# A change to a kernel

A Trainium2 kernel in Tile. Each change is traced through the code before it is run; then its result is given, and at the end why.

## The inputs

From the reference program:

~~~python
D_MODEL = 1024
BATCH = 1
SEQ = 2048
DEPTH = 2
CHUNK = 64
MIX_WIDTH = D_MODEL
ATT_HEADS = 8
ATT_HEAD_DIM = 64
ATT_WIDTH = ATT_HEADS * ATT_HEAD_DIM
LEFT_CHUNKS = 8
BAND = (LEFT_CHUNKS + 1) * CHUNK
REL_CLIP = 256
RET_HEADS = 4
RET_HEAD_DIM = 128
RET_WIDTH = RET_HEADS * RET_HEAD_DIM
SPLIT_WIDTHS = (ATT_WIDTH, ATT_WIDTH, ATT_WIDTH, ATT_WIDTH,
                RET_WIDTH, RET_WIDTH, RET_WIDTH, RET_WIDTH)
IN_WIDTH = sum(SPLIT_WIDTHS)
EPS = 1e-6
ROPE_BASE = 10000.0
NEG_INF = -1e30
kernel_name = "hybrid_chunked_attn_retention"
_drawn_inputs = setup_inputs
def setup_inputs(seed: int = 0) -> dict:
    key = jax.random.key(seed)
    kx, kg, ki, ko, kb, kf = jax.random.split(key, 6)
    x = jax.random.normal(kx, (BATCH, SEQ, D_MODEL), jnp.float32)
    positions = jnp.arange(SEQ, dtype=jnp.int32)
    norm_gain = 1.0 + 0.02 * jax.random.normal(kg, (DEPTH, D_MODEL), jnp.float32)
    w_in = jax.random.normal(ki, (DEPTH, D_MODEL, IN_WIDTH), jnp.float32) * D_MODEL ** -0.5
    w_out = jax.random.normal(ko, (DEPTH, MIX_WIDTH, D_MODEL), jnp.float32) * MIX_WIDTH ** -0.5
    rel_bias = 0.1 * jax.random.normal(kb, (DEPTH, ATT_HEADS, 2 * REL_CLIP + 1), jnp.float32)
    final_gain = 1.0 + 0.02 * jax.random.normal(kf, (D_MODEL,), jnp.float32)
    return {"x": x, "positions": positions, "norm_gain": norm_gain, "w_in": w_in,
            "w_out": w_out, "rel_bias": rel_bias, "final_gain": final_gain}
def setup_inputs(seed=0):
    import zlib
    import numpy as np
    out = dict(_drawn_inputs(seed))
    spreads = {}
    factors = {'rel_bias': 8.0, 'final_gain': 2.703}
    for name, (base, spread) in spreads.items():
        noise = np.random.default_rng([zlib.crc32(name.encode()), seed]).standard_normal(out[name].shape)
        drawn = base * np.exp(spread * noise) if base else spread * noise
        out[name] = __import__('jax').numpy.asarray(drawn.astype(out[name].dtype))
    for name, factor in factors.items():
        out[name] = (out[name] * factor).astype(out[name].dtype)
    return out
~~~

## The kernel

This version passes the check below. Parts that the changes do not touch are left out, as marked.

~~~python
from contextlib import ExitStack
import concourse.bass as bass
import concourse.tile as tile
from concourse import mybir
from concourse.masks import make_identity
from concourse._compat import with_exitstack
F16 = mybir.dt.float16
BF16 = mybir.dt.bfloat16
F32 = mybir.dt.float32
I32 = mybir.dt.int32
AF = mybir.ActivationFunctionType
ALU = mybir.AluOpType
AX = mybir.AxisListType
PSUM = bass.MemoryType.PSUM
DRAM = bass.MemoryType.DRAM
P = 128
EPS = 1e-6
SQRT_HALF_PI = 1.5707963267948966
RELW = 767
NEG = -1e20
@with_exitstack
def hybrid_trunk(ctx: ExitStack, tc: tile.TileContext, x, pos, gain, w_in, w_out, rel, fgain,
                 invf, dmask, dcol, out):
    nc = tc.nc
    SEQ, D = x.shape
    DEPTH = w_in.shape[0]
    KT = D // P
    NT = SEQ // P
    NS = SEQ // 512
    NSW = 4
    act, dve, pool, pe, sp = nc.scalar, nc.vector, nc.gpsimd, nc.tensor, nc.sync
    cp = ctx.enter_context(tc.tile_pool(name="cp", bufs=1))
    b1 = ctx.enter_context(tc.tile_pool(name="b1", bufs=1))
    b2 = ctx.enter_context(tc.tile_pool(name="b2", bufs=2))
    b3 = ctx.enter_context(tc.tile_pool(name="b3", bufs=3))
    hp = ctx.enter_context(tc.tile_pool(name="hp", bufs=NS))
    w4 = ctx.enter_context(tc.tile_pool(name="w4", bufs=5))
    gp = ctx.enter_context(tc.tile_pool(name="gp", bufs=5))
    dp = ctx.enter_context(tc.tile_pool(name="dp", bufs=1, space=DRAM))
    psD = ctx.enter_context(tc.tile_pool(name="psD", bufs=2, space=PSUM))
    psS = ctx.enter_context(tc.tile_pool(name="psS", bufs=1, space=PSUM))
    psR = ctx.enter_context(tc.tile_pool(name="psR", bufs=2, space=PSUM))
    warm = cp.tile([P, 1], F32, tag="warm", name="warm")
    pool.memset(warm, 0.0)
    act.activation(warm, warm, AF.Exp)
    ones = cp.tile([P, P], BF16, tag="ones", name="ones")
    pool.memset(ones, 1.0)
    ident = cp.tile([P, P], F32, tag="ident", name="ident")
    make_identity(nc, ident)
    mhalf = cp.tile([P, 1], F32, tag="mhalf", name="mhalf")
    pool.memset(mhalf, -0.5)
    gsb = cp.tile([P, DEPTH * KT], F32, tag="gsb", name="gsb")
    invf_sb = cp.tile([P, 1], F32, tag="invf", name="invf_sb")
    msk = cp.tile([P, 4, P], F32, tag="msk", name="msk")
    dcs = cp.tile([P, 12], F32, tag="dcs", name="dcs")
    y_d = [dp.tile([P, D], F32, tag=f"y_d{t}", name=f"y_d{t}") for t in range(NT)]
    x_d = [dp.tile([P, D], F32, tag=f"x_d{t}", name=f"x_d{t}") for t in range(NT)]
    tab_d = [dp.tile([2, P, 512], F32, tag=f"tab{n}", name=f"tab{n}") for n in range(NS)]
    TWO_PI = 6.283185307179586
    P1 = TWO_PI * 4096.0
    PA, PB, PC, PD = 25600.0, 134.0, 1.921875, 84.0 / 16384.0
    PE_ = P1 - PA - PB - PC - PD
    QA = 6.28125
    QB = round((TWO_PI - QA) * 2.0 ** 21) / 2.0 ** 21
    QC = TWO_PI - QA - QB
    MAGIC = 12582912.0
    PI_CL = 3.14159250259399414
    def tables(n):
        T = n
        pi = b1.tile([P, 256], I32, tag="raw", name=f"pi{n}")
        for hf in range(2):
            o = n * 512 + hf * 256
            sp.dma_start(pi[hf * 64:(hf + 1) * 64, :], pos[None, o:o + 256].to_broadcast([64, 256]))
        wk = w4.tile([P, 4, 256], F32, tag="w4", name=f"rtw{T}")
        ang, k, r, k2 = (wk[:, i, :] for i in range(4))
        dve.tensor_copy(ang, pi)
        dve.tensor_scalar(ang, ang, invf_sb[:, 0:1], None, op0=ALU.mult)
        def rnd(dst, src, mul):
            dve.tensor_scalar(dst, src, mul, MAGIC, op0=ALU.mult, op1=ALU.add)
            dve.tensor_scalar(dst, dst, -MAGIC, None, op0=ALU.add)
        def sub(dst, kk, c):
            dve.scalar_tensor_tensor(out=dst, in0=kk, scalar=-c, in1=dst, op0=ALU.mult, op1=ALU.add)
        rnd(k, ang, 1.0 / P1)
        for c in (PA, PB, PC):
            sub(ang, k, c)
        yield
        dve.scalar_tensor_tensor(out=r, in0=k, scalar=-(PD + PE_), in1=ang, op0=ALU.mult, op1=ALU.add)
        rnd(k2, r, 1.0 / TWO_PI)
        sub(ang, k2, QA)
        sub(ang, k, PD)
        sub(ang, k2, QB)
        sub(ang, k, PE_)
        sub(ang, k2, QC)
        yield
        dve.tensor_scalar(ang, ang, PI_CL, -PI_CL, op0=ALU.min, op1=ALU.max)
        dve.tensor_scalar(k, ang, SQRT_HALF_PI, -TWO_PI, op0=ALU.is_gt, op1=ALU.mult)
        dve.scalar_tensor_tensor(out=k, in0=ang, scalar=SQRT_HALF_PI, in1=k, op0=ALU.add, op1=ALU.add)
        dve.tensor_scalar(k, k, PI_CL, -PI_CL, op0=ALU.min, op1=ALU.max)
        act.activation(r, ang, AF.Sin)
        act.activation(k2, k, AF.Sin)
        dve.tensor_scalar(ang, r, -1.0, None, op0=ALU.mult)
        yield
        for hf in range(2):
            sl = slice(hf * 64, hf * 64 + 64)
            cs = slice(hf * 256, hf * 256 + 256)
            sp.dma_start(tab_d[n][0, 0:64, cs], k2[sl, :])
            sp.dma_start(tab_d[n][0, 64:128, cs], k2[sl, :])
            sp.dma_start(tab_d[n][1, 0:64, cs], ang[sl, :])
            sp.dma_start(tab_d[n][1, 64:128, cs], r[sl, :])
        tab_done[0] = True
        yield
    def pow2_scale(mx, lo, nm):
        e = b2.tile([P, 1], I32, tag="p2e", name=f"e{nm}")
        s = b2.tile([P, 1], I32, tag="p2s", name=f"s{nm}", bufs=8)
        i = b2.tile([P, 1], I32, tag="p2i", name=f"i{nm}", bufs=24)
# ... lines 116 to 121 left out
    def mul_cols(tag, a, b, c, nm, bufs=4):
        t_ = b2.tile([P, 1], F32, tag=tag, name=f"{tag}{nm}", bufs=bufs)
        if b is None:
            pool.tensor_scalar(t_, a, c, None, op0=ALU.mult)
        else:
            pool.tensor_scalar(t_, a, c, None, op0=ALU.mult)
            pool.tensor_tensor(t_, t_, b, op=ALU.mult)
        return t_
    hT = {}
    def rms(xt, scale, nm, on_dve=False):
        sq = w4.tile([P, D], F32, tag="w4", name=f"sq{nm}")
        ss = b2.tile([P, 1], F32, tag="ss", name=f"ss{nm}")
        if on_dve:
            dve.tensor_tensor_reduce(out=sq, in0=xt, in1=xt, scale=1.0, scalar=0.0, op0=ALU.mult, op1=ALU.add,
                                     accum_out=ss)
        else:
            act.activation(sq, xt, AF.Square, accum_out=ss)
        dve.tensor_scalar(ss, ss, 1.0 / (D * scale * scale), EPS / (scale * scale), op0=ALU.mult, op1=ALU.add)
        rs = b2.tile([P, 1], F32, tag="rs", name=f"rs{nm}")
        pool.tensor_tensor(rs, ss, mhalf, op=ALU.pow)
        return rs, sq
    def norm(l, t, xt, on_dve=False):
        n, a = divmod(t, 4)
        if a == 0:
            hT[l, n] = (hp.tile([P, KT, 512], F16, tag="hTh", name=f"hTh{l}_{n}"),
                        hp.tile([P, KT, 512], F16, tag="hTl", name=f"hTl{l}_{n}"))
        hh, hl = hT[l, n]
        rs, xr = rms(xt, 1024.0, f"n{l}_{t}", on_dve)
        act.activation(xr, xt, AF.Copy, scale=rs[:, 0:1])
        yield
        transpose_split(xr, hh[:, :, a * P:(a + 1) * P], hl[:, :, a * P:(a + 1) * P], f"n{l}_{t}")
        yield
    def transpose_split(src, dh, dl, nm):
        pt = psS.tile([P, KT, P], F32, tag="pt", name=f"pt{nm}")
        for kt in range(KT):
            pe.transpose(pt[:, kt, :], src[:, kt * P:(kt + 1) * P], ident)
        act.activation(dh, pt, AF.Copy)
        dve.tensor_tensor(dl, pt, dh, op=ALU.subtract)
    TSEC = (0, 1, 4, 5)
    VSEC = (2, 6, 3, 7)
    def load_sec(src, nm):
        st = w4.tile([P, KT, P], F32, tag="w4", name=f"st{nm}")
        sp.dma_start(st, src.rearrange("(k p) c -> p k c", p=P))
        return st
    def gained(st, l, on_dve=False):
        eng = dve if on_dve else pool
        eng.tensor_tensor(st, st, gsb[:, l * KT:(l + 1) * KT, None].to_broadcast([P, KT, P]), op=ALU.mult)
    def absmax(st, nm):
        m1 = b2.tile([P, 1], F32, tag="m1", name=f"m1{nm}", bufs=4)
        dve.tensor_reduce(m1, st.rearrange("p k c -> p (k c)"), axis=AX.X, op=ALU.max, apply_absolute_value=True)
        return m1
    def allsum(m1, nm):
        mb = b2.tile([P, 1], BF16, tag="mb", name=f"mb{nm}")
        dve.tensor_copy(mb, m1)
        ps = psR.tile([P, 512], F32, tag="small", name=f"ms{nm}")
        pe.matmul(ps[:, 0:1], ones, mb, start=True, stop=True)
        m2 = b2.tile([P, 1], F32, tag="m2", name=f"m2{nm}")
        dve.tensor_scalar(m2, ps[:, 0:1], 2.0 ** -20, None, op0=ALU.max)
        return m2
    def convert(st, dh, dl, s_):
        act.activation(dh, st, AF.Copy, scale=s_[:, 0:1])
        yield
        dve.scalar_tensor_tensor(out=dl, in0=st, scalar=s_[:, 0:1], in1=dh, op0=ALU.mult, op1=ALU.subtract)
        yield
    class Grp:
        tdone = 0
        vdone = 0
    def prep_T(l, s, g):
        nm = f"T{l}_{s}"
        g.h = b3.tile([P, 4, KT, P], F16, tag="wh", name=f"wh{nm}")
        g.l = b3.tile([P, 4, KT, P], F16, tag="wl", name=f"wl{nm}")
        sv, iv = [None] * 4, [None] * 4
        c0 = s * P
        sts = [load_sec(w_in[l, :, TSEC[0] * 512 + c0:TSEC[0] * 512 + c0 + P], f"{nm}0")]
        yield
        for j in range(4):
            if j < 3:
                o = TSEC[j + 1] * 512 + c0
                sts.append(load_sec(w_in[l, :, o:o + P], f"{nm}{j + 1}"))
            gained(sts[j], l, (l, s, j) == (0, 0, 0))
            yield
            m1 = absmax(sts[j], f"{nm}{j}")
            yield
            yield
            m = allsum(m1, f"{nm}{j}")
            sv[j], iv[j] = pow2_scale(m, None, f"{nm}{j}")
            yield from convert(sts[j], g.h[:, j], g.l[:, j], sv[j])
            g.tdone = j + 1
            if j == 1:
                g.negc = mul_cols("negc", iv[0], iv[1], -(2.0 ** 9), nm)
                g.cinv = mul_cols("cinv", sv[0], sv[1], 2.0 ** -9, nm)
            if j == 2:
                g.urq = mul_cols("urq", iv[2], None, 2.0 ** -10, nm)
            if j == 3:
                g.urk = mul_cols("urk", iv[3], None, 2.0 ** -10, nm)
    def prep_V(l, s, g):
        nm = f"V{l}_{s}"
        g.vh = b3.tile([P, KT, 512], F16, tag="wh", name=f"wh{nm}")
        g.vl = b3.tile([P, KT, 512], F16, tag="wl", name=f"wl{nm}")
        c0 = s * P
        sts = []
        def ld(j):
            o = VSEC[j] * 512 + c0
            sts.append(load_sec(w_in[l, :, o:o + P], f"{nm}{j}"))
        def cv(j, s_):
            return convert(sts[j], g.vh[:, :, j * P:(j + 1) * P], g.vl[:, :, j * P:(j + 1) * P], s_)
        ld(0)
        ld(1)
        yield
        iv = [None] * 3
        for j in range(2):
            gained(sts[j], l)
            yield
            m1 = absmax(sts[j], f"{nm}{j}")
            yield
            yield
            m = allsum(m1, f"{nm}{j}")
            sv, iv[j] = pow2_scale(m, None, f"{nm}{j}")
            yield from cv(j, sv)
            ld(2 + j)
        gained(sts[2], l)
        m2 = absmax(sts[2], f"{nm}2")
        yield
        gained(sts[3], l)
        m3 = absmax(sts[3], f"{nm}3")
        dve.tensor_tensor(m2, m2, m3, op=ALU.max)
        yield
        yield
        m = allsum(m2, f"{nm}2")
        sv, iv[2] = pow2_scale(m, None, f"{nm}2")
        g.urv = mul_cols("urv", iv[1], None, 2.0 ** -10, nm)
        g.ugh = mul_cols("ugh", iv[2], None, 2.0 ** -11, nm)
        g.ka = mul_cols("ka", iv[0], iv[2], 2.0 ** -19, nm)
        gk = mul_cols("gqk", iv[2], dcs[:, 4 + s:5 + s], 2.0 ** -11, nm)
        dve.tensor_tensor(gk, gk, gk, op=ALU.mult)
        dve.reciprocal(gk, gk)
        g.ra = mul_cols("ra", gk, dcs[:, 8 + s:9 + s], 1.0, nm)
        g.re = mul_cols("re", gk, None, EPS, nm)
        yield from cv(2, sv)
        yield from cv(3, sv)
        g.vdone = 4
    def prep_Omax(l, go):
        nm = f"O{l}"
        mm = b2.tile([P, 1], F32, tag="omax", name=f"omax{nm}")
        st = load_sec(w_out[l, :, 0:P], f"{nm}m0")
        for j in range(KT):
            yield
            m1 = absmax(st, f"{nm}m{j}")
            if j + 1 < KT:
                st = load_sec(w_out[l, :, (j + 1) * P:(j + 2) * P], f"{nm}m{j + 1}")
            if j == 0:
                dve.tensor_copy(mm, m1)
            else:
                dve.tensor_tensor(mm, mm, m1, op=ALU.max)
        yield
        yield
        m = allsum(mm, nm)
        sv, iv = pow2_scale(m, None, nm)
        go.os = b2.tile([P, 1], F32, tag="o_s", name=f"o_s{l}")
        go.oi = b2.tile([P, 1], F32, tag="o_i", name=f"o_i{l}")
# ... lines 282 to 284 left out
    def prep_O(l, c, g, go):
        nm = f"O{l}_{c}"
        g.vh = b3.tile([P, KT, 512], F16, tag="wh", name=f"wh{nm}")
        g.vl = b3.tile([P, KT, 512], F16, tag="wl", name=f"wl{nm}")
        sts = [load_sec(w_out[l, :, c * 512:c * 512 + P], f"{nm}0")]
        yield
        for j in range(4):
            if j < 3:
                o = c * 512 + (j + 1) * P
                sts.append(load_sec(w_out[l, :, o:o + P], f"{nm}{j + 1}"))
            yield from convert(sts[j], g.vh[:, :, j * P:(j + 1) * P], g.vl[:, :, j * P:(j + 1) * P], go.os)
    toep = {}
    def bias_scratch(l, s):
        for hh in range(2):
            h = 2 * s + hh
            d = dp.tile([P * RELW], F32, tag=f"toep{l}_{h}", name=f"toep{l}_{h}")
            sp.dma_start(d.rearrange("(p w) -> p w", w=RELW),
                         rel[l * 8 + h:l * 8 + h + 1, :].to_broadcast([P, RELW]))
            toep[l, h] = d
        yield
    def bias_tiles(l, s, g):
        g.bias = []
        for hh in range(2):
            h = 2 * s + hh
            bt = b3.tile([P, 640], F32, tag="bias", name=f"bias{l}_{h}")
            sp.dma_start(bt, toep[l, h][127:127 + P * (RELW - 1)].rearrange("(p w) -> p w", w=RELW - 1)[:, 0:640])
            pool.memset(bt[0:64, 576:640], NEG)
            pool.memset(bt[64:128, 0:64], NEG)
            dve.tensor_scalar(bt, bt, g.cinv[:, 0:1], None, op0=ALU.mult)
            g.bias.append(bt)
            yield
    ring = {}
    class St:
        pass
    def dense_T(l, s, n, g, st):
        hh, hl = hT[l, n]
        nm = f"{l}_{s}_{n}"
        st.tabc = b1.tile([P, 512], F32, tag="tabc", name=f"tabc{nm}")
        st.tabs = b1.tile([P, 512], F32, tag="tabs", name=f"tabs{nm}")
        for j in range(4):
# ... lines 325 to 329 left out
            ps = psD.tile([P, 512], F32, tag="dense", name=f"dT{nm}_{j}")
# ... lines 331 to 348 left out
            if j == 0:
                st.q = b2.tile([P, 2, 512], F16, tag="q", name=f"q{nm}")
                qh = b1.tile([P, 512], F16, tag="qh", name=f"qh{nm}")
                ql = b1.tile([P, 512], F16, tag="ql", name=f"ql{nm}")
# ... lines 353 to 358 left out
            elif j == 1:
                st.k = b3.tile([P, 2, 512], F16, tag="k", name=f"k{nm}")
                st.kl = b3.tile([P, 512], F16, tag="kl", name=f"kl{nm}")
                kh = b1.tile([P, 512], F16, tag="qh", name=f"kh{nm}")
# ... lines 363 to 367 left out
            else:
                u = g.urq if j == 2 else g.urk
                raw = b1.tile([P, 512], F32, tag="raw", name=f"raw{nm}_{j}")
                swp = b1.tile([P, 512], F32, tag="swp", name=f"swp{nm}_{j}")
                rot = b2.tile([P, 512], F32, tag=f"rot{j}", name=f"rot{nm}_{j}")
                act.activation(raw, ps, AF.Copy, scale=u[:, 0:1])
                sp.dma_start(swp[0:64, :], raw[64:128, :])
                sp.dma_start(swp[64:128, :], raw[0:64, :])
                pool.tensor_tensor(rot, raw, st.tabc, op=ALU.mult)
                pool.tensor_tensor(swp, swp, st.tabs, op=ALU.mult)
                dve.tensor_tensor(rot, rot, swp, op=ALU.add)
                if j == 2:
                    st.rq = rot
                else:
                    st.rk = rot
            yield
    def dense_V(l, s, n, g, st):
        hh, hl = hT[l, n]
        nm = f"{l}_{s}_{n}"
        st.vh = b3.tile([P, 4, P], F16, tag="vh", name=f"vh{nm}")
        st.vl = b3.tile([P, 4, P], F16, tag="vl", name=f"vl{nm}")
        st.rv, st.g = [], []
        while g.vdone < 4:
            pull(1)
        for a in range(4):
            ps = psD.tile([P, 512], F32, tag="dense", name=f"dV{nm}_{a}")
# ... lines 394 to 400 left out
            rv = gp.tile([P, P], F32, tag="rv", name=f"rv{nm}_{a}")
            gt = gp.tile([P, 256], F32, tag="gt", name=f"gt{nm}_{a}")
# ... lines 403 to 411 left out
    def attention(l, s, n, g, st, prev):
        units = []
        for a in range(4):
            for hx in range(2):
                units.append((a, hx))
        ya = {}
        pend = None
        def qk(a, hx):
            u = St()
            u.a, u.hx = a, hx
            nm = f"{l}_{s}_{n}_{a}_{hx}"
            u.nm = nm
            w1 = (4 - a) * P if n > 0 else 0
            w2 = (a + 1) * P
            u.W = w1 + w2
            base = 512 - w1
            S = psS.tile([P, 1024], F32, tag="S", name=f"S{nm}")
            cs = slice(a * P, (a + 1) * P)
            pieces = []
            if w1:
                pieces.append((prev, a * P, 512, base))
            pieces.append((st, 0, w2, 512))
            r = slice(hx * 64, hx * 64 + 64)
            for (q_, c0, c1, o) in pieces:
                pe.matmul(S[:, o:o + c1 - c0], st.q[:, hx, cs], q_.k[:, hx, c0:c1], start=True, stop=False)
            for (q_, c0, c1, o) in pieces:
                pe.matmul(S[:, o:o + c1 - c0], st.q[r, hx, cs], q_.kl[r, c0:c1], start=False, stop=True)
            sb = b1.tile([P, 640], F32, tag="sb", name=f"sb{nm}")
            nm_ = b2.tile([P, 1], F32, tag="nmx", name=f"nmx{nm}")
            dve.tensor_tensor_reduce(out=sb[:, 0:u.W], in0=S[:, base:512 + w2], in1=g.bias[hx][:, 640 - u.W:640],
                                     scale=g.negc[:, 0:1], scalar=3.0e38, op0=ALU.add, op1=ALU.min, accum_out=nm_)
            u.p = b2.tile([P, 640], F32, tag="p", name=f"p{nm}")
            u.l = b2.tile([P, 1], F32, tag="l", name=f"l{nm}")
            act.activation(u.p[:, 0:u.W], sb[:, 0:u.W], AF.Exp, bias=nm_[:, 0:1], scale=-1.0, accum_out=u.l)
            return u
        def tp(u):
            nb = u.W // P
            pt = psS.tile([P, KT, P], F32, tag="pt", name=f"pt{u.nm}")
            for b in range(nb):
                pe.transpose(pt[:, b, :], u.p[:, b * P:(b + 1) * P], ident)
            u.ph = b2.tile([P, 5, P], F16, tag="ph", name=f"ph{u.nm}")
            u.pl = b2.tile([P, 5, P], F16, tag="pl", name=f"pl{u.nm}")
            act.activation(u.ph[:, 0:nb, :], pt[:, 0:nb, :], AF.Copy, scale=2.0 ** 14)
            dve.scalar_tensor_tensor(out=u.pl[:, 0:nb, :], in0=pt[:, 0:nb, :], scalar=2.0 ** 14, in1=u.ph[:, 0:nb, :],
                                     op0=ALU.mult, op1=ALU.subtract)
            u.r = b2.tile([P, 1], F32, tag="rl", name=f"rl{u.nm}")
            dve.reciprocal(u.r, u.l)
            dve.tensor_tensor(u.r, u.r, g.ka, op=ALU.mult)
        def pv(u):
            nb = u.W // P
            t = 4 * n + u.a
            o = psR.tile([P, 512], F32, tag="small", name=f"o{u.nm}")
            vs = slice(u.hx * 64, u.hx * 64 + 64)
            for b in range(nb):
                tk = t - nb + 1 + b
                q_ = st if tk // 4 == n else prev
                a_ = tk % 4
                pe.matmul(o[:, 0:64], u.ph[:, b, :], q_.vh[:, a_, vs], start=(b == 0), stop=False)
                pe.matmul(o[:, 0:64], u.ph[:, b, :], q_.vl[:, a_, vs], start=False, stop=False)
                pe.matmul(o[:, 0:64], u.pl[:, b, :], q_.vh[:, a_, vs], start=False, stop=(b == nb - 1))
            if u.hx == 0:
                ya[u.a] = b2.tile([P, P], F32, tag="ya", name=f"ya{u.nm}")
            y = ya[u.a]
            dve.scalar_tensor_tensor(out=y[:, vs], in0=o[:, 0:64], scalar=u.r[:, 0:1], in1=st.g[u.a][:, vs],
                                     op0=ALU.mult, op1=ALU.mult)
            if u.hx == 1:
                sp.dma_start(y_d[t][:, s * P:(s + 1) * P], y)
        ret = retention(l, s, n, g, st)
        for i, (a, hx) in enumerate(units):
            u = qk(a, hx)
            yield
            if pend is not None:
                pv(pend)
            if i % 2 == 1:
                next(ret, None)
            yield
            tp(u)
            if i % 2 == 0:
                next(ret, None)
            pend = u
            yield
        pv(pend)
        yield
    def retention(l, s, n, g, st):
        for a in range(4):
# ... lines 497 to 500 left out
            r1 = psR.tile([P, 512], F32, tag="small", name=f"r1{nm}")
            pe.matmul(r1[:, 0:P], st.rk[:, cs], st.rq[:, cs], start=True, stop=True)
            dT = b1.tile([P, P], F32, tag="dT", name=f"dT{nm}")
            if not last:
                pe.transpose(r1[:, P:2 * P], st.rk[:, cs], ident)
                kt_ = b1.tile([P, P], F32, tag="ktok", name=f"ktok{nm}")
# ... lines 507 to 509 left out
            r2 = psR.tile([P, 512], F32, tag="small", name=f"r2{nm}")
# ... lines 511 to 513 left out
            if not last:
                pe.matmul(r2[:, P:2 * P], kt_, st.rv[a], start=True, stop=True)
                ns = b2.tile([P, P], F32, tag="state", name=f"state{nm}")
# ... lines 517 to 522 left out
            ss = b2.tile([P, 1], F32, tag="rss", name=f"rss{nm}")
            sq = b1.tile([P, P], F32, tag="rsq", name=f"rsq{nm}")
            act.activation(sq, r2[:, 0:P], AF.Square, accum_out=ss)
            dve.tensor_scalar(ss, ss, g.ra[:, 0:1], g.re[:, 0:1], op0=ALU.mult, op1=ALU.add)
            pool.tensor_tensor(ss, ss, mhalf, op=ALU.pow)
            y = b2.tile([P, P], F32, tag="yr", name=f"yr{nm}")
            dve.scalar_tensor_tensor(out=y, in0=r2[:, 0:P], scalar=ss[:, 0:1], in1=st.g[a][:, P:256],
                                     op0=ALU.mult, op1=ALU.mult)
            sp.dma_start(y_d[t][:, 512 + s * P:512 + (s + 1) * P], y)
            yield
    def y_load(l, t):
        u = St()
        u.nm = f"y{l}_{t}"
        u.t = t
        u.y = w4.tile([P, D], F32, tag="w4", name=f"yy{u.nm}")
        sp.dma_start(u.y, y_d[t])
        return u
    def x_load(l, u):
        u.x = w4.tile([P, D], F32, tag="w4", name=f"xx{u.nm}")
        sp.dma_start(u.x, x[u.t * P:(u.t + 1) * P, :] if l == 0 else x_d[u.t])
    def y_scale(u, go):
        m = b2.tile([P, 1], F32, tag="ym", name=f"ym{u.nm}")
        dve.tensor_reduce(m, u.y, axis=AX.X, op=ALU.max, apply_absolute_value=True)
        sy, iy = pow2_scale(m, 2.0 ** -80, u.nm)
        act.activation(u.y, u.y, AF.Copy, scale=sy[:, 0:1])
        u.sc = b2.tile([P, 1], F32, tag="osc", name=f"osc{u.nm}")
        dve.tensor_tensor(u.sc, iy, go.oi, op=ALU.mult)
    def y_split(u):
        u.h = b1.tile([P, KT, P], F16, tag=("raw", "tabc")[u.t % 2], name=f"yh{u.nm}")
        u.lo = b1.tile([P, KT, P], F16, tag=("swp", "tabs")[u.t % 2], name=f"yl{u.nm}")
        transpose_split(u.y, u.h, u.lo, u.nm)
    def wout(l, go, gc, us):
        pnorm = None
        for t in range(NT):
            u = us[t]
            for i in range(6):
                c = i // 3
                if i == 0 and t + 1 < NT:
                    y_scale(us[t + 1], go)
                if i == 1 and pnorm is not None:
                    next(pnorm)
                if i == 1 and t + 1 < NT:
                    x_load(l, us[t + 1])
                if i == 3 and t + 1 < NT:
                    y_split(us[t + 1])
                if i == 4 and t + 2 < NT:
                    us.append(y_load(l, t + 2))
                if i == 5 and pnorm is not None:
                    next(pnorm)
                if i % 3 == 0:
                    ps = psD.tile([P, 512], F32, tag="dense", name=f"dO{l}_{t}_{c}")
                for m in range(8 * (i % 3), 8 * (i % 3) + 8):
                    kt, w = divmod(m, 3)
                    h_, w_ = ((u.h, gc[c].vh), (u.h, gc[c].vl), (u.lo, gc[c].vh))[w]
                    pe.matmul(ps, h_[:, kt, :], w_[:, kt, :], start=(m == 0), stop=(m == 23))
                if i % 3 == 2:
                    xs = u.x[:, c * 512:(c + 1) * 512]
                    dve.scalar_tensor_tensor(out=xs, in0=ps, scalar=u.sc[:, 0:1], in1=xs, op0=ALU.mult, op1=ALU.add)
                if i < 5:
                    yield
            if l + 1 < DEPTH:
                sp.dma_start(x_d[t], u.x)
                pnorm = norm(l + 1, t, u.x)
            else:
                rs, sq = rms(u.x, 1.0, f"f{t}")
                dve.scalar_tensor_tensor(out=sq, in0=u.x, scalar=rs[:, 0:1], in1=ring["fg"], op0=ALU.mult, op1=ALU.mult)
                sp.dma_start(out[t * P:(t + 1) * P, :], sq)
            yield
        if pnorm is not None:
            for _ in pnorm:
                pass
        yield
    bg = []
    def push(gen, steps):
        bg.append([gen, steps])
    def pull(k):
        for _ in range(k):
            while bg:
                try:
                    next(bg[0][0])
                    bg[0][1] -= 1
                    break
                except StopIteration:
                    bg.pop(0)
    def drain(gen):
        for _ in gen:
            pass
    groups = {}
    def grp(l, s):
        if (l, s) not in groups:
            groups[l, s] = Grp()
        return groups[l, s]
    def run(gen, att, thirds):
        left = thirds
        for _ in gen:
            if att[0] is not None and next(att[0], att) is att:
                att[0] = None
            todo = sum(max(b[1], 0) for b in bg)
            if todo == 0 and bg:
                todo = 1
            pull(-(-todo // max(left, 1)))
            left -= 1
    tab_done = [False]
    def norms_from_input(ts):
        for t in ts:
            xt = w4.tile([P, D], F32, tag="w4", name=f"xin{t}")
            sp.dma_start(xt, x[t * P:(t + 1) * P, :])
            yield from norm(0, t, xt)
    xa = b3.tile([P, 2, D], F32, tag="wh", name="xa")
    xb = b3.tile([P, 2, D], F32, tag="wl", name="xb")
    xs0 = [xa[:, 0, :], xa[:, 1, :], xb[:, 0, :], xb[:, 1, :]]
    sp.dma_start(xs0[0], x[0:P, :])
    g00 = grp(0, 0)
    pT = prep_T(0, 0, g00)
    next(pT)
    sp.dma_start(gsb, gain)
    for t in range(1, 4):
        sp.dma_start(xs0[t], x[t * P:(t + 1) * P, :])
    n0 = norm(0, 0, xs0[0], True)
    next(n0)
    next(pT)
    next(pT)
    next(pT)
    next(n0)
    for _ in range(3):
        next(pT)
    sp.dma_start(invf_sb, invf)
    sp.dma_start(msk, dmask)
    sp.dma_start(dcs, dcol)
    def start():
        for t in range(1, 4):
            yield from norm(0, t, xs0[t], True)
        yield
    states = {}
    st0 = St()
    states[0, 0, 0] = st0
    d0 = dense_T(0, 0, 0, g00, st0)
    next(d0)
    next(d0)
    sg = start()
    for t in range(1, 4):
        next(sg)
        next(sg)
        next(d0)
    push(pT, 15)
    push(prep_V(0, 0, g00), 18)
    push(tables(0), 4)
    push(bias_scratch(0, 0), 1)
    push(bias_tiles(0, 0, g00), 2)
    for n in range(1, NS):
        push(norms_from_input(range(4 * n, 4 * n + 4)), 8)
        push(tables(n), 4)
    att = [None]
    for l in range(DEPTH):
        gO = [Grp(), Grp()]
        go = Grp()
        for s in range(NSW):
            g = grp(l, s)
            for n in range(NS):
# ... lines 682 to 688 left out
                if n == 0 and not first:
                    push(bias_scratch(l, s), 1)
                    push(bias_tiles(l, s, g), 2)
                if n == min(1, NS - 1):
                    if s + 1 < NSW:
                        push(prep_T(l, s + 1, grp(l, s + 1)), 21)
                    else:
                        push(prep_O(l, 0, gO[0], go), 9)
                if n == min(2, NS - 1) and s == 0:
                    push(prep_Omax(l, go), 11)
                run(dT, att, 24)
                if n == NS - 1:
                    if s + 1 < NSW:
                        push(prep_V(l, s + 1, grp(l, s + 1)), 18)
                    else:
                        push(prep_O(l, 1, gO[1], go), 9)
                run(dense_V(l, s, n, g, st), att, 12)
                if att[0] is not None:
                    drain(att[0])
                att = [attention(l, s, n, g, st, states.get((l, s, n - 1)))]
        pull(1000)
        if l + 1 < DEPTH:
            push(prep_T(l + 1, 0, grp(l + 1, 0)), 21)
        else:
            ring["fg"] = b3.tile([P, D], F32, tag="wh", name="fg")
            sp.dma_start(ring["fg"], fgain.to_broadcast([P, D]))
        us = [y_load(l, 0)]
        x_load(l, us[0])
        us.append(y_load(l, 1))
        y_scale(us[0], go)
        y_split(us[0])
        run(wout(l, go, gO, us), att, 6 * NT)
        pull(1000)
        if l + 1 < DEPTH:
            push(prep_V(l + 1, 0, grp(l + 1, 0)), 18)
def _consts():
    import numpy as np
    i64 = np.arange(64, dtype=np.float32)
    lin = i64 * np.float32(1.0 / 63.0)
    lin[-1] = 1.0
    inv = np.float32(1.0) / (10000.0 ** lin.astype(np.float64)).astype(np.float32)
    invf = np.concatenate([inv, inv]).astype(np.float32)[:, None]
    g = 1.0 - 2.0 ** (-5.0 - np.arange(4, dtype=np.float64))
    sc = 128.0 ** -0.5
    j = np.arange(128)[:, None]
    i = np.arange(128)[None, :]
    dmask = np.zeros((128, 4, 128))
    dcol = np.zeros((128, 12))
    p = np.arange(128)
    for h in range(4):
        m = g[h] ** (np.abs(i - j) - (i + 1.0)) * sc
        dmask[:, h] = np.where(j // 64 <= i // 64, m, 0.0)
        dcol[:, h] = g[h] ** (127.0 - p) * sc
        dcol[:, 4 + h] = g[h] ** (p + 1.0)
        dcol[:, 8 + h] = g[h] ** (2.0 * (p + 1.0)) / 128.0
    return invf, dmask.astype(np.float32), dcol.astype(np.float32)
# ... lines 745 to 758 left out
def kernel(**inputs):
# ... lines 760 to 766 left out
    for name, a in arrays_of(inputs).items():
        arrays[f"in_{name}_dram"] = a
        args.append(nc.dram_tensor(f"in_{name}_dram", a.shape, _mybir.dt.from_np(a.dtype), kind="ExternalInput").ap())
    shape = arrays["in_x_dram"].shape
    args.append(nc.dram_tensor("out_0_dram", shape, _mybir.dt.from_np(_np.dtype("float32")), kind="ExternalOutput").ap())
# ... lines 772 to 776 left out
~~~

## The check

Each version is built for the chip and then run in the instruction-level simulator with its race detector on. The run must end, and the outputs must be finite and agree with the reference within bounds. A version can fail by a data race, a semaphore race, a deadlock, NaN or inf, wrong values, a read of memory that it has not written, or a refusal by the build. The simulator fills memory that was never written with NaN and refuses most reads of bytes that still belong to an earlier tile. Tile gives a tile its slot at its first write; tiles of one tag take their slots in the order in which the code first writes them, while other ready work may be reordered; a deadlock over slots is found when the kernel is built.

## Change 1, to the kernel above

~~~diff
--- before.py
+++ after.py
@@ -29,6 +29,7 @@
     NS = SEQ // 512
     NSW = 4
     act, dve, pool, pe, sp = nc.scalar, nc.vector, nc.gpsimd, nc.tensor, nc.sync
+    E = mybir.EngineType
     cp = ctx.enter_context(tc.tile_pool(name="cp", bufs=1))
     b1 = ctx.enter_context(tc.tile_pool(name="b1", bufs=1))
     b2 = ctx.enter_context(tc.tile_pool(name="b2", bufs=2))
@@ -40,6 +41,7 @@
     psD = ctx.enter_context(tc.tile_pool(name="psD", bufs=2, space=PSUM))
     psS = ctx.enter_context(tc.tile_pool(name="psS", bufs=1, space=PSUM))
     psR = ctx.enter_context(tc.tile_pool(name="psR", bufs=2, space=PSUM))
+    ctx.enter_context(tc.manual_schedule(engines={E.PE, E.DVE, E.Activation, E.Pool, E.SP}))
     warm = cp.tile([P, 1], F32, tag="warm", name="warm")
     pool.memset(warm, 0.0)
     act.activation(warm, warm, AF.Exp)
@@ -128,79 +130,105 @@
             pool.tensor_tensor(t_, t_, b, op=ALU.mult)
         return t_
     hT = {}
-    def rms(xt, scale, nm, on_dve=False):
-        sq = w4.tile([P, D], F32, tag="w4", name=f"sq{nm}")
+    def rms(xt, scale, nm, junk, on_dve=False):
         ss = b2.tile([P, 1], F32, tag="ss", name=f"ss{nm}")
         if on_dve:
-            dve.tensor_tensor_reduce(out=sq, in0=xt, in1=xt, scale=1.0, scalar=0.0, op0=ALU.mult, op1=ALU.add,
+            dve.tensor_tensor_reduce(out=junk, in0=xt, in1=xt, scale=1.0, scalar=0.0, op0=ALU.mult, op1=ALU.add,
                                      accum_out=ss)
         else:
-            act.activation(sq, xt, AF.Square, accum_out=ss)
+            act.activation(junk, xt, AF.Square, accum_out=ss)
         dve.tensor_scalar(ss, ss, 1.0 / (D * scale * scale), EPS / (scale * scale), op0=ALU.mult, op1=ALU.add)
         rs = b2.tile([P, 1], F32, tag="rs", name=f"rs{nm}")
         pool.tensor_tensor(rs, ss, mhalf, op=ALU.pow)
-        return rs, sq
-    def norm(l, t, xt, on_dve=False):
+        return rs
+    def norm(l, t, xt, xr, psum, on_dve=False):
         n, a = divmod(t, 4)
         if a == 0:
             hT[l, n] = (hp.tile([P, KT, 512], F16, tag="hTh", name=f"hTh{l}_{n}"),
                         hp.tile([P, KT, 512], F16, tag="hTl", name=f"hTl{l}_{n}"))
         hh, hl = hT[l, n]
-        rs, xr = rms(xt, 1024.0, f"n{l}_{t}", on_dve)
+        nm = f"n{l}_{t}"
+        pt = None
+        if xr is None:
+            pt = psS.tile([P, KT, P], F32, tag=psum, name=f"pt{nm}")
+            rs = rms(xt, 1024.0, nm, pt.rearrange("p k c -> p (k c)"), on_dve)
+            xr = xt
+        else:
+            rs = rms(xt, 1024.0, nm, xr, on_dve)
+        yield
         act.activation(xr, xt, AF.Copy, scale=rs[:, 0:1])
         yield
-        transpose_split(xr, hh[:, :, a * P:(a + 1) * P], hl[:, :, a * P:(a + 1) * P], f"n{l}_{t}")
-        yield
-    def transpose_split(src, dh, dl, nm):
-        pt = psS.tile([P, KT, P], F32, tag="pt", name=f"pt{nm}")
+        if pt is None:
+            pt = psS.tile([P, KT, P], F32, tag=psum, name=f"pt{nm}")
+        transpose_split(xr, hh[:, :, a * P:(a + 1) * P], hl[:, :, a * P:(a + 1) * P], pt)
+        yield
+    def transpose_split(src, dh, dl, pt):
         for kt in range(KT):
             pe.transpose(pt[:, kt, :], src[:, kt * P:(kt + 1) * P], ident)
         act.activation(dh, pt, AF.Copy)
         dve.tensor_tensor(dl, pt, dh, op=ALU.subtract)
     TSEC = (0, 1, 4, 5)
     VSEC = (2, 6, 3, 7)
-    def load_sec(src, nm):
-        st = w4.tile([P, KT, P], F32, tag="w4", name=f"st{nm}")
-        sp.dma_start(st, src.rearrange("(k p) c -> p k c", p=P))
-        return st
-    def gained(st, l, on_dve=False):
+    def load_sec(src, nm, halves=False):
+        v = src.rearrange("(k p) c -> p k c", p=P)
+        if not halves:
+            st = w4.tile([P, KT, P], F32, tag="w4", name=f"st{nm}")
+            sp.dma_start(st, v)
+            return [(st, 0, KT)]
+        h = KT // 2
+        st = [b2.tile([P, h, P], F32, tag=("rot2", "rot3")[i], name=f"st{nm}_{i}") for i in range(2)]
+        for i in range(2):
+            sp.dma_start(st[i], v[:, i * h:(i + 1) * h, :])
+        return [(st[i], i * h, (i + 1) * h) for i in range(2)]
+    def gained(sts, l, on_dve=False):
         eng = dve if on_dve else pool
-        eng.tensor_tensor(st, st, gsb[:, l * KT:(l + 1) * KT, None].to_broadcast([P, KT, P]), op=ALU.mult)
-    def absmax(st, nm):
-        m1 = b2.tile([P, 1], F32, tag="m1", name=f"m1{nm}", bufs=4)
-        dve.tensor_reduce(m1, st.rearrange("p k c -> p (k c)"), axis=AX.X, op=ALU.max, apply_absolute_value=True)
-        return m1
-    def allsum(m1, nm):
-        mb = b2.tile([P, 1], BF16, tag="mb", name=f"mb{nm}")
+        for (st, k0, k1) in sts:
+            eng.tensor_tensor(st, st, gsb[:, l * KT + k0:l * KT + k1, None].to_broadcast([P, k1 - k0, P]), op=ALU.mult)
+    def absmax(sts, nm):
+        m1 = b2.tile([P, len(sts)], F32, tag="m1", name=f"m1{nm}", bufs=4)
+        for i, (st, k0, k1) in enumerate(sts):
+            dve.tensor_reduce(m1[:, i:i + 1], st.rearrange("p k c -> p (k c)"), axis=AX.X, op=ALU.max,
+                              apply_absolute_value=True)
+        if len(sts) == 2:
+            dve.tensor_tensor(m1[:, 0:1], m1[:, 0:1], m1[:, 1:2], op=ALU.max)
+        return m1[:, 0:1]
+    def lowp(m1, nm):
+        mb = b2.tile([P, 1], BF16, tag="mb", name=f"mb{nm}", bufs=4)
         dve.tensor_copy(mb, m1)
+        return mb
+    def allsum(mb, nm):
         ps = psR.tile([P, 512], F32, tag="small", name=f"ms{nm}")
         pe.matmul(ps[:, 0:1], ones, mb, start=True, stop=True)
         m2 = b2.tile([P, 1], F32, tag="m2", name=f"m2{nm}")
         dve.tensor_scalar(m2, ps[:, 0:1], 2.0 ** -20, None, op0=ALU.max)
         return m2
-    def convert(st, dh, dl, s_):
-        act.activation(dh, st, AF.Copy, scale=s_[:, 0:1])
-        yield
-        dve.scalar_tensor_tensor(out=dl, in0=st, scalar=s_[:, 0:1], in1=dh, op0=ALU.mult, op1=ALU.subtract)
+    def convert(sts, dh, dl, s_):
+        for (st, k0, k1) in sts:
+            act.activation(dh[:, k0:k1, :], st, AF.Copy, scale=s_[:, 0:1])
+        yield
+        for (st, k0, k1) in sts:
+            dve.scalar_tensor_tensor(out=dl[:, k0:k1, :], in0=st, scalar=s_[:, 0:1], in1=dh[:, k0:k1, :],
+                                     op0=ALU.mult, op1=ALU.subtract)
         yield
     class Grp:
         tdone = 0
         vdone = 0
-    def prep_T(l, s, g):
+    def prep_T(l, s, g, halves=False):
         nm = f"T{l}_{s}"
         g.h = b3.tile([P, 4, KT, P], F16, tag="wh", name=f"wh{nm}")
         g.l = b3.tile([P, 4, KT, P], F16, tag="wl", name=f"wl{nm}")
         sv, iv = [None] * 4, [None] * 4
         c0 = s * P
-        sts = [load_sec(w_in[l, :, TSEC[0] * 512 + c0:TSEC[0] * 512 + c0 + P], f"{nm}0")]
+        sts = [load_sec(w_in[l, :, TSEC[0] * 512 + c0:TSEC[0] * 512 + c0 + P], f"{nm}0", halves)]
         yield
         for j in range(4):
             if j < 3:
                 o = TSEC[j + 1] * 512 + c0
-                sts.append(load_sec(w_in[l, :, o:o + P], f"{nm}{j + 1}"))
+                sts.append(load_sec(w_in[l, :, o:o + P], f"{nm}{j + 1}", halves))
             gained(sts[j], l, (l, s, j) == (0, 0, 0))
             yield
-            m1 = absmax(sts[j], f"{nm}{j}")
+            yield
+            m1 = lowp(absmax(sts[j], f"{nm}{j}"), f"{nm}{j}")
             yield
             yield
             m = allsum(m1, f"{nm}{j}")
@@ -232,7 +260,8 @@
         for j in range(2):
             gained(sts[j], l)
             yield
-            m1 = absmax(sts[j], f"{nm}{j}")
+            yield
+            m1 = lowp(absmax(sts[j], f"{nm}{j}"), f"{nm}{j}")
             yield
             yield
             m = allsum(m1, f"{nm}{j}")
@@ -240,11 +269,15 @@
             yield from cv(j, sv)
             ld(2 + j)
         gained(sts[2], l)
+        yield
+        yield
         m2 = absmax(sts[2], f"{nm}2")
-        yield
         gained(sts[3], l)
+        yield
+        yield
         m3 = absmax(sts[3], f"{nm}3")
         dve.tensor_tensor(m2, m2, m3, op=ALU.max)
+        m2 = lowp(m2, f"{nm}2")
         yield
         yield
         m = allsum(m2, f"{nm}2")
@@ -273,6 +306,7 @@
                 dve.tensor_copy(mm, m1)
             else:
                 dve.tensor_tensor(mm, mm, m1, op=ALU.max)
+        mm = lowp(mm, nm)
         yield
         yield
         m = allsum(mm, nm)
@@ -313,7 +347,19 @@
             dve.tensor_scalar(bt, bt, g.cinv[:, 0:1], None, op0=ALU.mult)
             g.bias.append(bt)
             yield
-    ring = {}
+    ring = {"pend": None}
+    deferred = []
+    def later(k, fn):
+        deferred.append([k, fn])
+    def tick():
+        due = []
+        for d in deferred:
+            d[0] -= 1
+            if d[0] <= 0:
+                due.append(d)
+        for d in due:
+            deferred.remove(d)
+            d[1]()
     class St:
         pass
     def dense_T(l, s, n, g, st):
@@ -373,9 +419,13 @@
                 act.activation(raw, ps, AF.Copy, scale=u[:, 0:1])
                 sp.dma_start(swp[0:64, :], raw[64:128, :])
                 sp.dma_start(swp[64:128, :], raw[0:64, :])
-                pool.tensor_tensor(rot, raw, st.tabc, op=ALU.mult)
-                pool.tensor_tensor(swp, swp, st.tabs, op=ALU.mult)
-                dve.tensor_tensor(rot, rot, swp, op=ALU.add)
+                def mul(rot=rot, raw=raw, swp=swp):
+                    pool.tensor_tensor(rot, raw, st.tabc, op=ALU.mult)
+                    pool.tensor_tensor(swp, swp, st.tabs, op=ALU.mult)
+                def add(rot=rot, swp=swp):
+                    dve.tensor_tensor(rot, rot, swp, op=ALU.add)
+                later(1, mul)
+                later(3, add)
                 if j == 2:
                     st.rq = rot
                 else:
@@ -415,7 +465,6 @@
             for hx in range(2):
                 units.append((a, hx))
         ya = {}
-        pend = None
         def qk(a, hx):
             u = St()
             u.a, u.hx = a, hx
@@ -451,12 +500,12 @@
                 pe.transpose(pt[:, b, :], u.p[:, b * P:(b + 1) * P], ident)
             u.ph = b2.tile([P, 5, P], F16, tag="ph", name=f"ph{u.nm}")
             u.pl = b2.tile([P, 5, P], F16, tag="pl", name=f"pl{u.nm}")
+            u.r = b2.tile([P, 1], F32, tag="rl", name=f"rl{u.nm}")
+            dve.reciprocal(u.r, u.l)
+            dve.tensor_tensor(u.r, u.r, g.ka, op=ALU.mult)
             act.activation(u.ph[:, 0:nb, :], pt[:, 0:nb, :], AF.Copy, scale=2.0 ** 14)
             dve.scalar_tensor_tensor(out=u.pl[:, 0:nb, :], in0=pt[:, 0:nb, :], scalar=2.0 ** 14, in1=u.ph[:, 0:nb, :],
                                      op0=ALU.mult, op1=ALU.subtract)
-            u.r = b2.tile([P, 1], F32, tag="rl", name=f"rl{u.nm}")
-            dve.reciprocal(u.r, u.l)
-            dve.tensor_tensor(u.r, u.r, g.ka, op=ALU.mult)
         def pv(u):
             nb = u.W // P
             t = 4 * n + u.a
@@ -480,18 +529,16 @@
         for i, (a, hx) in enumerate(units):
             u = qk(a, hx)
             yield
-            if pend is not None:
-                pv(pend)
+            if ring["pend"] is not None:
+                ring["pend"]()
             if i % 2 == 1:
                 next(ret, None)
             yield
             tp(u)
             if i % 2 == 0:
                 next(ret, None)
-            pend = u
-            yield
-        pv(pend)
-        yield
+            ring["pend"] = lambda u=u: pv(u)
+            yield
     def retention(l, s, n, g, st):
         for a in range(4):
             t = 4 * n + a
@@ -525,10 +572,12 @@
             act.activation(sq, r2[:, 0:P], AF.Square, accum_out=ss)
             dve.tensor_scalar(ss, ss, g.ra[:, 0:1], g.re[:, 0:1], op0=ALU.mult, op1=ALU.add)
             pool.tensor_tensor(ss, ss, mhalf, op=ALU.pow)
-            y = b2.tile([P, P], F32, tag="yr", name=f"yr{nm}")
-            dve.scalar_tensor_tensor(out=y, in0=r2[:, 0:P], scalar=ss[:, 0:1], in1=st.g[a][:, P:256],
-                                     op0=ALU.mult, op1=ALU.mult)
-            sp.dma_start(y_d[t][:, 512 + s * P:512 + (s + 1) * P], y)
+            def fin(t=t, a=a, r2=r2, ss=ss, nm=nm):
+                y = b2.tile([P, P], F32, tag="yr", name=f"yr{nm}")
+                dve.scalar_tensor_tensor(out=y, in0=r2[:, 0:P], scalar=ss[:, 0:1], in1=st.g[a][:, P:256],
+                                         op0=ALU.mult, op1=ALU.mult)
+                sp.dma_start(y_d[t][:, 512 + s * P:512 + (s + 1) * P], y)
+            later(1, fin)
             yield
     def y_load(l, t):
         u = St()
@@ -550,7 +599,15 @@
     def y_split(u):
         u.h = b1.tile([P, KT, P], F16, tag=("raw", "tabc")[u.t % 2], name=f"yh{u.nm}")
         u.lo = b1.tile([P, KT, P], F16, tag=("swp", "tabs")[u.t % 2], name=f"yl{u.nm}")
-        transpose_split(u.y, u.h, u.lo, u.nm)
+        transpose_split(u.y, u.h, u.lo, psS.tile([P, KT, P], F32, tag="pt", name=f"pt{u.nm}"))
+    def final(t, xt):
+        junk = psS.tile([P, D], F32, tag="S", name=f"fj{t}")
+        rs = rms(xt, 1.0, f"f{t}", junk)
+        yield
+        dve.scalar_tensor_tensor(out=xt, in0=xt, scalar=rs[:, 0:1], in1=ring["fg"], op0=ALU.mult, op1=ALU.mult)
+        sp.dma_start(out[t * P:(t + 1) * P, :], xt)
+        yield
+        yield
     def wout(l, go, gc, us):
         pnorm = None
         for t in range(NT):
@@ -559,7 +616,10 @@
                 c = i // 3
                 if i == 0 and t + 1 < NT:
                     y_scale(us[t + 1], go)
-                if i == 1 and pnorm is not None:
+                if i == 1 and ring["pend"] is not None and ring["att_done"]:
+                    ring["pend"]()
+                    ring["pend"] = None
+                if i in (1, 3) and pnorm is not None:
                     next(pnorm)
                 if i == 1 and t + 1 < NT:
                     x_load(l, us[t + 1])
@@ -582,11 +642,9 @@
                     yield
             if l + 1 < DEPTH:
                 sp.dma_start(x_d[t], u.x)
-                pnorm = norm(l + 1, t, u.x)
+                pnorm = norm(l + 1, t, u.x, None, "S")
             else:
-                rs, sq = rms(u.x, 1.0, f"f{t}")
-                dve.scalar_tensor_tensor(out=sq, in0=u.x, scalar=rs[:, 0:1], in1=ring["fg"], op0=ALU.mult, op1=ALU.mult)
-                sp.dma_start(out[t * P:(t + 1) * P, :], sq)
+                pnorm = final(t, u.x)
             yield
         if pnorm is not None:
             for _ in pnorm:
@@ -597,6 +655,7 @@
         bg.append([gen, steps])
     def pull(k):
         for _ in range(k):
+            assert bg or k > 100
             while bg:
                 try:
                     next(bg[0][0])
@@ -615,19 +674,24 @@
     def run(gen, att, thirds):
         left = thirds
         for _ in gen:
+            tick()
             if att[0] is not None and next(att[0], att) is att:
                 att[0] = None
+            ring["att_done"] = att[0] is None
             todo = sum(max(b[1], 0) for b in bg)
             if todo == 0 and bg:
                 todo = 1
-            pull(-(-todo // max(left, 1)))
+            if bg:
+                pull(-(-todo // max(left, 1)))
             left -= 1
     tab_done = [False]
     def norms_from_input(ts):
         for t in ts:
             xt = w4.tile([P, D], F32, tag="w4", name=f"xin{t}")
             sp.dma_start(xt, x[t * P:(t + 1) * P, :])
-            yield from norm(0, t, xt)
+            sq = w4.tile([P, D], F32, tag="w4", name=f"sq{t}")
+            yield
+            yield from norm(0, t, xt, sq, "pt")
     xa = b3.tile([P, 2, D], F32, tag="wh", name="xa")
     xb = b3.tile([P, 2, D], F32, tag="wl", name="xb")
     xs0 = [xa[:, 0, :], xa[:, 1, :], xb[:, 0, :], xb[:, 1, :]]
@@ -638,20 +702,20 @@
     sp.dma_start(gsb, gain)
     for t in range(1, 4):
         sp.dma_start(xs0[t], x[t * P:(t + 1) * P, :])
-    n0 = norm(0, 0, xs0[0], True)
+    n0 = norm(0, 0, xs0[0], w4.tile([P, D], F32, tag="w4", name="sqp0"), "pt", True)
     next(n0)
-    next(pT)
-    next(pT)
-    next(pT)
     next(n0)
-    for _ in range(3):
+    for _ in range(4):
+        next(pT)
+    next(n0)
+    while g00.tdone < 1:
         next(pT)
     sp.dma_start(invf_sb, invf)
     sp.dma_start(msk, dmask)
     sp.dma_start(dcs, dcol)
     def start():
         for t in range(1, 4):
-            yield from norm(0, t, xs0[t], True)
+            yield from norm(0, t, xs0[t], w4.tile([P, D], F32, tag="w4", name=f"sqp{t}"), ("pt", "S")[t % 2], True)
         yield
     states = {}
     st0 = St()
@@ -663,14 +727,15 @@
     for t in range(1, 4):
         next(sg)
         next(sg)
+        next(sg)
         next(d0)
-    push(pT, 15)
-    push(prep_V(0, 0, g00), 18)
+    push(pT, 17)
+    push(prep_V(0, 0, g00), 22)
     push(tables(0), 4)
     push(bias_scratch(0, 0), 1)
     push(bias_tiles(0, 0, g00), 2)
     for n in range(1, NS):
-        push(norms_from_input(range(4 * n, 4 * n + 4)), 8)
+        push(norms_from_input(range(4 * n, 4 * n + 4)), 16)
         push(tables(n), 4)
     att = [None]
     for l in range(DEPTH):
@@ -691,7 +756,7 @@
                     push(bias_tiles(l, s, g), 2)
                 if n == min(1, NS - 1):
                     if s + 1 < NSW:
-                        push(prep_T(l, s + 1, grp(l, s + 1)), 21)
+                        push(prep_T(l, s + 1, grp(l, s + 1)), 25)
                     else:
                         push(prep_O(l, 0, gO[0], go), 9)
                 if n == min(2, NS - 1) and s == 0:
@@ -699,7 +764,7 @@
                 run(dT, att, 24)
                 if n == NS - 1:
                     if s + 1 < NSW:
-                        push(prep_V(l, s + 1, grp(l, s + 1)), 18)
+                        push(prep_V(l, s + 1, grp(l, s + 1)), 22)
                     else:
                         push(prep_O(l, 1, gO[1], go), 9)
                 run(dense_V(l, s, n, g, st), att, 12)
@@ -707,9 +772,7 @@
                     drain(att[0])
                 att = [attention(l, s, n, g, st, states.get((l, s, n - 1)))]
         pull(1000)
-        if l + 1 < DEPTH:
-            push(prep_T(l + 1, 0, grp(l + 1, 0)), 21)
-        else:
+        if l + 1 == DEPTH:
             ring["fg"] = b3.tile([P, D], F32, tag="wh", name="fg")
             sp.dma_start(ring["fg"], fgain.to_broadcast([P, D]))
         us = [y_load(l, 0)]
@@ -717,10 +780,14 @@
         us.append(y_load(l, 1))
         y_scale(us[0], go)
         y_split(us[0])
-        run(wout(l, go, gO, us), att, 6 * NT)
+        wo = wout(l, go, gO, us)
+        run((next(wo) for _ in range(30)), att, 30)
+        if l + 1 < DEPTH:
+            push(prep_T(l + 1, 0, grp(l + 1, 0), True), 25)
+        run(wo, att, 6 * NT - 30)
         pull(1000)
         if l + 1 < DEPTH:
-            push(prep_V(l + 1, 0, grp(l + 1, 0)), 18)
+            push(prep_V(l + 1, 0, grp(l + 1, 0)), 22)
 def _consts():
     import numpy as np
     i64 = np.arange(64, dtype=np.float32)
~~~

### Trace

1. The diff, in order.
- `E` and `ctx.enter_context(tc.manual_schedule(engines={E.PE, E.DVE, E.Activation, E.Pool, E.SP}))`: scheduling of all five engines.
- `rms` takes `junk`; `norm` takes `xr`, `psum` and has three yields. With `xr is None` its PSUM tile `pt` is both the scratch of the square and the target of the transposes.
- `load_sec`, `gained`, `absmax`, `convert`: lists of pieces; `halves` uses tags `rot2`/`rot3`.
- `lowp` (tag `mb`, 4 slots) split from `allsum`; extra yields in `prep_T`, `prep_V`.
- `later`/`tick`: rotary `mul`/`add` and retention's `fin` deferred.
- `pend` moves to `ring["pend"]`; attention loses its tail yield.
- `tp`: reciprocal moved earlier.
- `final` uses tag `S` as scratch; `wout` steps `pnorm` at i = 1, 3, 5 and passes `norm(l + 1, t, u.x, None, "S")`.
- `pull` assertion, `run` ticks, prologue order, step counts, and `prep_T` pushed after 30 steps of `wout`.

2. `manual_schedule`. By its name and its engine set it hands the instruction order of those engines to the code. The rest of the diff agrees: much of it moves instructions later by a counted number of steps, which fits an issue order that follows written order. Slot waits must then be checked against written order on each engine.

3. PSUM space. `psD` takes 2 banks, `psS` takes tags `S` (4096 bytes, 2 banks) and `pt` (2 banks), `psR` takes 2: 8 of 8. The new users of `S` are [128, 8, 128] and [128, 1024] fp32, 4096 bytes each, so no tag grows. ACT writing fp32 squares into PSUM is a legal 4-byte write.

4. Prologue. Can w4's 5 slots run out? `pT` loads st0; `sqp0` is second. Four `next(pT)` load st1, scale, and reduce. The third `next(n0)` transposes `sqp0`, ending it. The `while g00.tdone < 1` loop runs `allsum` and `convert`, then loads st2. About three tiles are live. In `start`, each `sqp{t}` is finished by its third `next(sg)`. `("pt", "S")[t % 2]` allocates only at the transposes, with the readers in the same step. This holds.

5. Rotary deferral. `later(1, mul)` fires at the tick after the yield that follows it, and `later(3, add)` two ticks later. With 24 steps for four j there should be six per j (the inner lines of `dense_T` are left out), so j = 2's `swp` is consumed before j = 3 writes the single-slot tag. For j = 3, `add` lands within the first ticks of `dense_V`, before this n's attention is created. `rot` is therefore written before retention reads it, and `raw`, `swp` and `tabc` are free before the next n.

6. Pending `pv`. The last unit's `pv` of attention n runs on the second step of attention n+1, during `dense_T` of n+2. Does anything it reads get replaced first? `gt` has 5 slots and 4 writes per n: n+1's a = 0 takes the fifth, a = 1..3 take n's slots 0..2, and n's slot 3 is wanted by a = 0 of n+2, which is written in the later `dense_V`. `vh` has 3 slots; n−1's is wanted by n+2's `dense_V`, also later. `ph`/`pl` have two slots each, and the next `tp` comes after the pending call. In order.

7. Pending `pv` at the layer's end. Attention has 8 units × 3 yields; the 25th `next` ends it, at iteration 24 of `wout`. At iteration 25 (t = 4, i = 1) `ring["att_done"]` is true and the last `pv` is written. It fills `y_d[15]`, loaded by `y_load(l, 15)` at t = 13, i = 4. Correct order.

8. `fin`. It holds one `small` slot of `psR` until the next tick. Between them only `pull` may allocate `small`, and one `ms` has the other slot. Two `allsum` calls in one pull would need the free slot reused, which allocation from a free pool permits. No failure is shown here.

9. w4 in `wout`, middle trip t = 5: x(4) held by `norm` until i = 5, plus x(5), y(6), x(6) at i = 1; y(6) ends at i = 3, y(7) arrives at i = 4. Four of five. `prep_T` with halves avoids w4; `rot2`/`rot3` hold j and j+1 in two slots each, after attention has ended.

10. Tag `S` in `wout`, l = 0. Two users share one slot (`psS`, bufs=1): `qk`'s `S = psS.tile([P, 1024], F32, tag="S", ...)` and norm's `pt`. Could they overlap in written order? The attention of s = 3, n = 3 is still unrun when `run((next(wo) for _ in range(30)), att, 30)` starts, and each iteration executes one `wout` step and then one attention step.
- Iterations 0..5 (t = 0): no `pnorm`. Attention: `qk` at iterations 0 and 3. At iteration 5 `pnorm = norm(1, 0, u.x, None, "S")` is created.
- Iteration 6: attention's 7th `next`, `qk` of unit 2; S is written by matmuls and read by DVE within that step.
- Iteration 7 (t = 1, i = 1): `next(pnorm)` writes `act.activation(junk, xt, AF.Square, accum_out=ss)` with `junk` a view of `pt`. This first write gives `pt` the only S slot, after unit 2's S is read.
- Iteration 9 (i = 3): `next(pnorm)` scales x in place. Then the 10th attention `next` is `qk` of unit 3: `pe.matmul(S[:, o:o + c1 - c0], ...)` needs that slot.
- Iteration 11 (i = 5): only here does `transpose_split` write `pe.transpose(pt[:, kt, :], ...)`, followed by the ACT and DVE reads that end `pt`.

So unit 3's matmuls wait for `pt` to be released; that release needs the transposes and their readers; the transposes are behind those matmuls in PE's written order.

11. Does anything break this cycle? `pt` cannot be freed after the square, since the same tile object receives the transposes. No other S slot exists. Attention is not drained before `wout`: `drain(att[0])` precedes creation of the new one, and `pull(1000)` only advances `bg`. A scheduler free to reorder could lift the ready transposes over the blocked matmuls, but PE is named in `manual_schedule`. The interval 7..11 contains iteration 9 on every run, with no dependence on timing. `final` is different: its junk tile has only the square as an access, so it is freed at once.

12. Remaining places. `lowp` reads m1 before more reductions, except `prep_V`'s `m2`, which is read after one more (`m3`); the tag has 4 slots. `absmax` returns column 0 after combining the halves. The `tp` reciprocal reads `u.l`, already written in `qk`. `pull(1)` asserts non-empty `bg`; its callers in `dense_T` are left out, and `dense_V` waits on a queued `prep_V`.

13. Weighing. The values, storage sizes and deferred calls trace cleanly. The slot cycle on `S` at t = 1 of layer 0's output projection follows from written order alone and is certain if `manual_schedule` keeps that order. A slot deadlock is found when the kernel is built, before any value is computed. The expected failure is a deadlock between unit 3's score matmuls and the norm's transposes.

Verdict before the run: it deadlocks (chance of passing: 8 in 100).

### Result

The version deadlocked.

~~~text
DeadlockException: Deadlock detected!
Tile bias0_3_3433 (needed by I-3434, InstDMACopy from kernel.py::344) is waiting for a slot of tag 'bias' of pool 'b3' (bufs=3); all of that tag's slots are held by bias0_0_588, bias0_1_593, bias0_2_3408.
If the tiles on a line above must be live at the same time, raise bufs= for their tag or give some of them another tag.
  line 839, in kernel: with _tile.TileContext(nc) as tc:
~~~

## Trying a fix

bias0_3_3433, needed by DMA I-3434, finds the 3 slots of `bias` held by bias0_0_588, bias0_1_593 and bias0_2_3408. With `n == 0`, `s = 1`, `push(bias_tiles(l, s, g), 2)` precedes `run(dT, att, 24)`, whose pulls write both tiles early. The attention of s = 0, n = 3 still reads `g.bias[0]` up to its 19th step and `g.bias[1]` up to its 22nd. bias0_3's `dve.tensor_scalar` stands before those DVE reads, and `manual_schedule` now keeps that order, so no slot is freed. The tiles must follow the old readers and precede the new attention: between the two `run` calls. A fourth slot would cost 2560 bytes per partition. Step 10's `S` cycle is the same slip: `pt` stays open across `qk`. A separate junk tile closes it.

~~~diff
--- before.py
+++ after.py
@@ -151,6 +151,6 @@
         pt = None
         if xr is None:
-            pt = psS.tile([P, KT, P], F32, tag=psum, name=f"pt{nm}")
-            rs = rms(xt, 1024.0, nm, pt.rearrange("p k c -> p (k c)"), on_dve)
+            junk = psS.tile([P, D], F32, tag=psum, name=f"nj{nm}")
+            rs = rms(xt, 1024.0, nm, junk, on_dve)
             xr = xt
         else:
@@ -754,5 +754,4 @@
                 if n == 0 and not first:
                     push(bias_scratch(l, s), 1)
-                    push(bias_tiles(l, s, g), 2)
                 if n == min(1, NS - 1):
                     if s + 1 < NSW:
@@ -763,4 +762,6 @@
                     push(prep_Omax(l, go), 11)
                 run(dT, att, 24)
+                if n == 0 and not first:
+                    push(bias_tiles(l, s, g), 2)
                 if n == NS - 1:
                     if s + 1 < NSW:
~~~

All eight `qk` steps should be written within the 24 iterations of `dense_T`, and `dense_V` likely gives 12 more, enough for both bias tiles before their attention starts. In `norm`, the junk tile ends with the square, and the transposes' tile opens and closes in one step, so `S` is never held across a `qk`. No tag grows. The risk is another slot cycle hidden so far, or a `pull` in a left-out line that meets an empty `bg`. The rest traced in order. Chance of passing: 72 in 100.

The patched version deadlocked.

~~~text
DeadlockException: Deadlock detected!
Tile bias0_3_3726 (needed by I-3727, InstDMACopy from kernel.py::344) is waiting for a slot of tag 'bias' of pool 'b3' (bufs=3); all of that tag's slots are held by bias0_0_588, bias0_1_593, bias0_2_3694.
If the tiles on a line above must be live at the same time, raise bufs= for their tag or give some of them another tag.
  line 840, in kernel: with _tile.TileContext(nc) as tc:
~~~

### A second try, on top of the first

The run shows that the cause held and the patch fell short; its claim that all `qk` steps are written within `run(dT, att, 24)` was wrong. The same tag fails: bias0_3_3726 (I-3727) waits while bias0_0_588, bias0_1_593 and bias0_2_3694 hold the three slots. The argument 24 of the first `run` only spaces the pulls: it likely counts both runs together, since the second gets 12, so `dense_T` likely yields 12 times. The old attention has 24 yields and takes one step per iteration, so about half remains for `dense_V`. The pushed `bias_tiles` are pulled in the first iterations of `dense_V`, before the 19th and 22nd steps with their last bias reads. The tiles must be written after `drain(att[0])`, which ends those reads whatever the counts, and before the new attention.

~~~diff
--- before.py
+++ after.py
@@ -762,6 +762,4 @@
                     push(prep_Omax(l, go), 11)
                 run(dT, att, 24)
-                if n == 0 and not first:
-                    push(bias_tiles(l, s, g), 2)
                 if n == NS - 1:
                     if s + 1 < NSW:
@@ -772,4 +770,6 @@
                 if att[0] is not None:
                     drain(att[0])
+                if n == 0 and not first:
+                    drain(bias_tiles(l, s, g))
                 att = [attention(l, s, n, g, st, states.get((l, s, n - 1)))]
         pull(1000)
~~~

After the drain every `qk` of the old weight group is written, so both old bias tiles can be released before either new one needs a slot; no count of left-out yields matters. `toep` must be filled by then: the scratch stands at most behind `prep_V`, which `dense_V` itself finishes. With 12 yields, the `gt`, `vh`, `k` and `swp` reuses still trace in order. The risk is a later cycle that this one hid, or a wrong order in left-out lines. Chance of passing: 78 in 100.

The patched version passed the check.

The run confirms the place after `drain(att[0])`; the `norm` hunk was not tested alone, and nothing ran on a chip. The patch cures the fault and gives up writing the new `bias` tiles in the background of `dense_T` and `dense_V`. Both tries guessed at left-out yields, but the second try's place for the tiles does not rest on that guess. "The tiles must be written after `drain(att[0])`" is too strong: after the 22nd attention step, before the drain, would also do. Even that is more than the slots need. Both messages show that `bias0_2` already held the third slot, so only `bias0_3` had to wait, and `bias0_0` gives its slot back after its last read in the 19th step. "between the two `run` calls" was false. No further place shows.

## Why change 1 failed

The rule, from the code and the messages: under a written order, a tile's first write must not wait for a slot whose holder's last reader stands, on its own engine, behind work that needs the new tile. Here the load of `bias0_3` waits for the DVE reads of `bias0_0`, and those reads stand behind the scaling of `bias0_3` on DVE. Before the change the same lines and `bufs=3` stood, and the scheduler could put ready attention work ahead of the blocked load and scaling. The same rule covers `S`, where one tile served both the square and the transposes: a slot must not stay open over another user's first write if the accesses that must come before its release are written later on an engine that the other user's work holds up.

On a chip. The build stops while the instructions are being ordered, so no program exists and nothing reaches a chip.

The trace in hindsight. The forecast was right, by a wrong cause. Step 2 supplied the needed premise; the rest missed the tag. Step 13 expected "a deadlock between unit 3's score matmuls and the norm's transposes", but both messages name tag `bias`, met earlier, when s = 1 begins. Step 12's "Remaining places" omits `bias_tiles`. Step 6 covers what the pending `pv` reads, and `pv` does not read `bias`; no step counts the bias tiles that the late attention's `qk` still reads.

Step 5's "there should be six per j" likely misled the first try as well: the failed run fits a `dense_T` that leaves part of the attention to `dense_V`.

Step 10 recounts: `qk` at iterations 0, 3, 6, 9; `pt` of tag `S` held over 7 to 11. That second fault looks real, but no run reported it. The patched version lacks it: the scratch is its own tile, `junk`, and `pt` is taken only at the transposes. Step 2's reading of `manual_schedule` was inferred from its name and the rest of the diff; the results fit it.

To carry over. When engines are put under a written order, recount every tag, unedited ones included, whose next tiles are first written before the last readers of the old ones: here two live plus two new against `bufs=3`.
